# A change to a kernel

A Trainium2 kernel in raw Bass. Each change is traced through the code before it is run; then its result is given, and at the end why.

## The inputs

From the reference program:

~~~python
D_MODEL = 1024
BATCH = 1
SEQ = 256
DEPTH = 2
HEAD_DIM = 64
N_Q_HEADS = 8
N_KV_HEADS = 2
GQA_GROUP = N_Q_HEADS // N_KV_HEADS
ATTN_WIDTH = N_Q_HEADS * HEAD_DIM
KV_WIDTH = N_KV_HEADS * HEAD_DIM
QKV_COLS = ATTN_WIDTH + 2 * KV_WIDTH
CONV_WIDTH = D_MODEL - ATTN_WIDTH
IN_COLS = QKV_COLS + 3 * CONV_WIDTH
D_FF = 2752
BLOCK = 128
WINDOW = 128
N_BUCKETS = 32
MAX_DISTANCE = 128
GRID_W = 64
ROPE_THETA = 10000.0
SHORT_K = 3
HYENA_EMB = 33
HYENA_FILTER_WIDTH = 64
HYENA_MIN_DECAY = math.log(1e-2) / 0.3
HYENA_MAX_DECAY = math.log(1e-2) / 1.5
EPS = 1e-6
NEG_INF = -1e30
N_EVEN = (DEPTH + 1) // 2
N_ODD = DEPTH // 2
DEPTH_2 = 1
MEM_LEN = 256
LRU_WIDTH = 512
LRU_BLOCKS = 8
LRU_BLOCK = LRU_WIDTH // LRU_BLOCKS
CONV_WIDTH_2 = 4
LRU_C = 8.0
MLA_HEADS = 8
QK_NOPE = 64
QK_ROPE = 32
QK_HEAD = QK_NOPE + QK_ROPE
V_DIM = 64
Q_LORA = 256
KV_LORA = 128
MLA_WIDTH = MLA_HEADS * V_DIM
Q_BLOCK = 128
MIX_WIDTH = LRU_WIDTH + MLA_WIDTH
OFF_Y = LRU_WIDTH
MEM_HEADS = 4
def setup_inputs(seed=0):
    out = dict(first_inputs(seed))
    for name, value in second_inputs(seed + 1).items():
        if name != "x":
            out[name + "_2"] = value
    return out
def setup_inputs(seed=0):
    import zlib
    import numpy as np
    out = dict(_drawn_inputs(seed))
    spreads = {}
    factors = {'rel_table': 3.23,
     'norm_g': 3.282,
     'a_qk_g': 8.0,
     'a_sink': 8.0,
     'b_conv_b': 7.248,
     'c_qk_g': 8.0,
     'd_conv_b': 4.168,
     'd_f_b1': 4.389,
     'd_f_b2': 4.673,
     'd_f_b3': 3.906,
     'd_f_freq': 7.364,
     'lru_b_a_2': 64.0,
     'lru_b_i_2': 64.0,
     'q_a_norm_2': 2.679,
     'mla_q_norm_2': 3.827,
     'mla_k_norm_2': 2.885,
     'mem_attn_norm_2': 8.0,
     'mem_norm_2': 8.0,
     'mem_q_norm_2': 8.0,
     'mem_k_norm_2': 8.0,
     'ffn_conv_b_2': 64.0,
     'lru_conv_b_2': 3.65,
     'lru_out_norm_2': 4.334,
     'mla_out_norm_2': 4.944,
     'ffn_norm_2': 8.0}
    for name, (base, spread) in spreads.items():
        noise = np.random.default_rng([zlib.crc32(name.encode()), seed]).standard_normal(out[name].shape)
        drawn = base * np.exp(spread * noise) if base else spread * noise
        out[name] = __import__('jax').numpy.asarray(drawn.astype(out[name].dtype))
    for name, factor in factors.items():
        out[name] = (out[name] * factor).astype(out[name].dtype)
    return out
~~~

## The kernel

This version passes the check below. Parts that the changes do not touch are left out, as marked.

~~~python
import math
import numpy as np
import concourse.bass as bass
from concourse import mybir
ACT = mybir.ActivationFunctionType
ALU = mybir.AluOpType
AXX = mybir.AxisListType.X
F32 = mybir.dt.float32
F32R = mybir.dt.float32r
I32 = mybir.dt.int32
P = 128
S = 256
D = 1024
KD = D // P
HD = 64
NFF = 22
# ... lines 17 to 23 left out
PADL, PADR = 3, 3
# ... lines 25 to 33 left out
    at, out = 0, {}
# ... lines 35 to 38 left out
PARAM, N_PARAM = columns([
    ("b_mod", 144), ("norm_g", 48), ("a_qg", 1), ("a_kg", 1), ("c_qg", 1), ("c_kg", 1),
    ("sink", 8), ("bconv_w", 12), ("bconv_b", 4), ("dconv_w", 36), ("dconv_b", 12), ("skip", 4),
    ("f_b", 3), ("f_freq", 1), ("attn_norm", 8), ("lconv_w", 32), ("lconv_b", 8), ("l_ba", 8),
    ("l_bi", 8), ("l_lam", 8), ("qa_norm", 2), ("kva_norm", 1), ("mq_norm", 1), ("mk_norm", 1), ("mq_swap", 1), ("mk_swap", 1), ("mk_nope", 1),
    ("lru_norm", 4), ("mla_norm", 4), ("mem_attn_norm", 8), ("mem_norm", 8), ("memq_norm", 1),
# ... lines 45 to 51 stand in the diff
def mod_plan():
    slot = {i: i for i in range(HEAD_MODS)}
    slot.update({i: i % 4 for i in range(HEAD_MODS, 20)})
    slot.update({20: 0, 21: 4})
    slot.update({i: i % 4 for i in range(22, 34)})
    slot.update({i: 2 + i % 2 for i in range(34, 48)})
    ffns, rows = {}, {}
# ... lines 59 to 108 left out
ITEMS, UNITS = stream_plan()
# ... lines 110 to 127 left out
    def mark(self, family, *key, n=1):
        self.now[family] = self.now.get(family, 0) + n
        assert (family, key) not in self.found, (family, key)
        self.found[family, key] = self.now[family]
        return self.sem(family), n
    def at(self, family, *key):
        if self.known is not None:
            return self.sem(family), self.known[family, key]
        return self.sem(family), 1
def build(nc, stream, param_d, const_d, bias_d, filter_d, x_d, mem_d, pos_d, c_d, out_d, known):
    sig = Signals(nc, known)
    mark, at = sig.mark, sig.at
    def sb(name, cols, dt=F32):
# ... lines 141 to 144 left out
    par, con = sb("par", N_PARAM), sb("con", N_CONST)
# ... lines 146 to 155 left out
    PR = sb("PR", NPROJ * PW)[:, :].rearrange("p (c t) -> p c t", t=PW)
    pr_flat = PR.rearrange("p c t -> p (c t)")
    scr = sb("scr", 2 * ITEM)
    knorm, cond = sb("knorm", 8), sb("cond", D)
    modv = sb("modv", 144)
    adav = sb("adav", 2 * 3 * 16)[:, :].rearrange("p (i k c) -> p i k c", k=2, c=8)
    SG, GH, GL = chunks("SG", 2), chunks("GH", 2, F32R), chunks("GL", 2, F32R)
    hstd = sb("hstd", S)
# ... lines 164 to 166 left out
    V = att[:, 2048:3072].rearrange("p (t n) -> p t n", t=2)
    small = sb("small", 57)
    rates = sb("rates", 48)
    tmp = chunks("tmp", 2)
# ... lines 171 to 173 left out
    bank = [nc.alloc_psum_tensor(f"bank{b}", [P, 512], F32)[:, :] for b in range(8)]
# ... lines 175 to 183 left out
    lat = kf_flat[:, 0:4 * S].rearrange("p (c t) -> p c t", t=S)
    def prm(name, i=0, n=1, rows=P):
        a = PARAM[name][0] + i
        return par[0:rows, a:a + n]
    def cst(name, i=0, n=None, rows=P):
        a, w = CONST[name]
        return con[0:rows, a + i:a + i + (w if n is None else n)]
    def bst(name, rows=P):
# ... lines 192 to 196 left out
    ones = cst("ones")
    ident = cst("ident")
# ... lines 199 to 212 left out
        last = {}
        for u, (_, item, _) in enumerate(UNITS):
# ... lines 215 to 228 left out
    def raw(u):
        _, item, col = UNITS[u]
        return slot(item)[:, col:col + UNIT]
    def part(which, u, k, m=P):
# ... lines 233 to 239 left out
        return modv[:, a:a + 8]
    in_done = {8 * (3 * l + i) + 5: (l, i) for l in range(2) for i in range(3)}
    gate_done = {8 * (3 * l + i) + 7: (l, i) for l in range(2) for i in range(3)}
# ... lines 243 to 249 stand in the diff
    for l in range(2):
        for i in range(3):
            a, b = ada(l, i)
            NORMS["sub", l, i] = dict(src=X, n=KD, gain=a, shift=b, at=0)
    NORMS["attn2"] = dict(src=X, n=KD, gain=prm("attn_norm", 0, 8), shift=None, at=0)
    NORMS["ckv"] = dict(src=PR[:, 10:11, body], n=1, gain=prm("kva_norm"), shift=None, out=lat[:, 2:3, :], second=1)
    NORMS["lru"] = dict(src=PR[:, 4:8, body], n=4, gain=prm("lru_norm", 0, 4), shift=None, at=0,
# ... lines 257 to 263 left out
    def norm_sq(k, c):
        N = NORMS[k]
        return N["sq"][c] if "sq" in N else SQ[:, 4 * N.get("second", 0) + c, :]
    def norm_rstd(k):
        N = NORMS[k]
        return N["rstd"] if "rstd" in N else tmp[:, N.get("second", 0), :]
    def norm_stat(k):
        N = NORMS[k]
        e = N.get("second", 0)
        return N["stat"] if "stat" in N else bank[4 if k == "lru" else 6][:, e * S:(e + 1) * S]
    def normed(k, c):
        return ("normed" if "out" in NORMS[k] else "norm_low"), k, c
    def qk_chunks(n):
        return [PR[:, j, body] for j in range(n)]
    q96 = [MIX[0:96, h, :] for h in range(8)]
    k96_pairs = [PR[0:96, j:j + 2, body] for j in (12, 14, 16, 8)]
    k96 = [k96_pairs[h // 2][:, h % 2, :] for h in range(8)]
    q_rate = {a: rates[:, 0:2 * n].rearrange("p (t h) -> p h t", t=2) for a, n in (("m", 8), ("e", 4))}
# ... lines 282 to 298 stand in the diff
        return dict(q=PR[lo:lo + HD, h // 2, body], k=PR[lo:lo + HD, 4 + h // 4, body],
                    v=[V[:, t, HD * (h // 4):HD * (h // 4) + HD] for t in range(2)])
    def mla_head(h):
        return dict(q=q96[h], k=k96[h], v=[V[:, t, 64 * h:64 * h + 64] for t in range(2)])
    def mem_head(h):
        return dict(q=PR[:, h, body], k=MK[h], v=[MV[:, t, P * h:P * h + P] for t in range(2)])
    ATT = {
# ... lines 306 to 310 left out
    def score_bank(a, h):
        banks = ATT[a].get("score_banks", (4, 5))
# ... lines 313 to 320 left out
    def att_bank(a, c):
        banks = ATT[a].get("banks", (0, 1, 2, 3))
        return banks[c % len(banks)]
    def turn_bank(a, h):
        banks = ATT[a].get("turn", (6, 7))
# ... lines 326 to 378 left out
    def first_unit(name):
        return UNIT_AT[name, 0]
# ... lines 381 to 392 left out
    with nc.Block() as block:
        @block.sync
        def _(sp):
            sp.dma_start(cond[:, :], c_d.partition_broadcast(P)).then_inc(*mark("c_in", n=16))
            sp.dma_start(par[:, :], param_d).then_inc(*mark("par_in", n=16))
            for name, n in ITEMS:
# ... lines 399 to 424 left out
                if name == ("ffn", 0, 3):
                    sp.dma_start(con[:, 2 * P:N_CONST], const_d[:, 2 * P:N_CONST]).then_inc(*mark("con_in", n=16))
# ... lines 427 to 456 left out
        def _(pe):
            reader = {}
            def take(b, *who):
                if b in reader:
                    pe.wait_ge(*at(*reader[b]))
                reader[b] = who
# ... lines 463 to 488 left out
            def ffn(f):
# ... lines 490 to 525 left out
                def head_up(b, units):
# ... lines 527 to 533 left out
                    for a, u in units:
                        pe.wait_ge(*at(*low_of(u)))
                        for k in range(KD):
                            pe.matmul(b[:, a * S:(a + 1) * S], part(WL, u, k), XH[:, k, :], start=False, stop=False,
                                      skip_group_check=True)
# ... lines 539 to 545 left out
                def down(c):
# ... lines 547 to 551 left out
                    if c == NFF - 1 and f == 4:
                        pe.wait_ge(*at(*low_of(u)))
                        for m in range(KD):
                            for w, x in ((WH, GH), (WH, GL), (WL, GH)):
                                last = pe.matmul(out(m), part(w, u, m), x[:, c % 2, :], start=False, stop=(w is WL),
                                                 skip_group_check=True)
                            last.then_inc(*mark("ffn_out", f, m))
                        return
                    if c == NFF - 1:
# ... lines 561 to 563 left out
                        for m in range(KD):
                            before = pe.matmul(out(m), part(WL, p, m), GH[:, (c - 1) % 2, :], start=False, stop=False,
                                               skip_group_check=True)
                            if m == KD - 1:
                                before.then_inc(*mark("ffn_down", f, c - 1))
                            for w, x in ((WH, GH), (WH, GL), (WL, GH)):
                                last = pe.matmul(out(m), part(w, u, m), x[:, c % 2, :], start=False, stop=(w is WL),
                                                 skip_group_check=True)
# ... lines 572 to 581 left out
                    for m in range(KD):
                        if c == 0 and m % 2 == 0:
                            take(m // 2, "x_added", f"ffn{f}", m + 1)
                        pe.matmul(out(m), part(WH, u, m), GH[:, c % 2, :], start=(c == 0 and m % 2 == 0), stop=False,
                                  skip_group_check=True)
# ... lines 587 to 590 left out
                    for m in range(KD):
                        last = pe.matmul(out(m), part(WL, u, m), GH[:, c % 2, :], start=False, stop=False,
                                         skip_group_check=True)
# ... lines 594 to 637 left out
            def projection(name, high, low, order=None):
# ... lines 639 to 641 left out
                def passes(j, parts, ks=None, last_ks=True):
                    u = UNIT_AT[name, j // per]
                    blk, b = (j % per) * kc, proj_bank(name, j)
                    for p in parts:
# ... lines 646 to 652 left out
                        for k in (ks or range(kc)):
                            if j == 0 and p != "lh":
                                pe.wait_ge(*at(*(high(k) if p == "hh" else low(k))))
                            last = pe.matmul(bank[b][:, 0:S], part(w, u, blk + k), x[:, k, :],
                                             start=(opens and k == (ks or [0])[0]), stop=(p == parts[-1] and k == kc - 1),
                                             skip_group_check=True)
# ... lines 659 to 668 left out
            def unit(name, passes, j):
                passes(j, ["hh", "hl", "lh"]).then_inc(*mark("product", name, j))
            def proj(name, high, low, between=lambda j: None, groups=by_chunk):
                passes = projection(name, high, low, [k for g in groups for k in g or ()])
                proj_first(name, passes, groups)
                for j in range(2, PROJ[name]["n"]):
                    unit(name, passes, j)
# ... lines 676 to 700 stand in the diff
                    b = SWAP_BANK[k][i % len(SWAP_BANK[k])]
                    take(b, "turned_sin", k, j)
                    pe.wait_ge(*at("head_normed", k, j))
                    pe.matmul(bank[b][0:r, 0:S], swap, HEADS[k]["src"][j], start=True, stop=True)\
                        .then_inc(*mark("swapped", k, j))
            def attention(a, waits, fill=lambda h, k: None, lead=lambda: None):
                A = ATT[a]
# ... lines 708 to 826 left out
            for l in range(2):
# ... lines 828 to 833 left out
                proj(f"wout{l}", lambda k: ("mixed", a, k) if k < 4 else ("high_conv", l, k - 4),
                     lambda k: ("low_att", a, k) if k < 4 else ("low_conv", l, k - 4), between=norm_follows(("sub", l, 2)),
                     groups=((4, 5, 6, 0, 1, 2), (7, 3)))
# ... lines 837 to 842 left out
            uk = m[:, 2048:2560].rearrange("p (h n) -> p h n", h=8)
            uv = m[:, 2560:3072]
# ... lines 845 to 850 left out
            def q_pair(p):
# ... lines 852 to 855 left out
                for i in range(2):
                    cols = slice(i * S, (i + 1) * S)
                    for k in range(2):
                        last = pe.matmul(bank[4 + p][:, cols], uq[:, k, 2 * p + i, :], PR[:, 8 + k, body], start=(k == 0),
# ... lines 860 to 877 stand in the diff
                for t in range(2):
                    for k in range(2):
                        pe.matmul(bank[6][:, 16 + t:17 + t], lat[:, k, t * P:(t + 1) * P], ones[:, 0:1], start=(k == 0), stop=(k == 1))
            def q_stats(p):
                pe.wait_ge(*at("q_squared", p))
                for t in range(2):
                    for h in (2 * p, 2 * p + 1):
                        last = pe.matmul(bank[6][:, 8 * t + h:8 * t + h + 1], SQ[0:96, h, t * P:(t + 1) * P], ones[0:96, 0:1],
                                         start=True, stop=True)
# ... lines 887 to 909 stand in the diff
                    for c in range(4):
                        take(c, "lru_gate", d, g, c)
                        pe.wait_ge(*at("lru_in", d, c))
                        pe.matmul(bank[c][:, 0:S], w[:, d, g, c, :], LRU[d]["X"][:, c, :], start=True, stop=True)\
                            .then_inc(*mark("lru_product", d, g, c))
            def memory_value(i):
                u = UNIT_AT["wmv", i]
                for which, x, what in ((WH, MH, "high"), (WH, ML, None), (WL, MH, "low")):
                    if what:
                        pe.wait_ge(*(at("high", u) if what == "high" else at(*low_of(u))))
                    for t in range(2):
                        if i == 0 and what == "high":
                            take(t, "mv_copied", t)
                        for k in range(2):
                            kk = 2 * i + k
                            last = pe.matmul(bank[t], x[:, kk, t * P:(t + 1) * P], part(which, u, k, 512),
                                             start=(kk == 0 and what == "high"), stop=(kk == 7 and what == "low"),
                                             skip_group_check=True)
                last.then_inc(*mark("mv_used", i))
            def win2_and_attention():
# ... lines 930 to 937 left out
                unit("win2", passes, 5)
                for j in range(6, 10):
                    unit("win2", passes, j)
                for p in range(4):
                    q_pair(p)
# ... lines 943 to 960 stand in the diff
                def lead():
                    unit("wmk", memory, 0)
                    unit("wmk", memory, 1)
                def fill(h, k):
                    if (h, k) in ((0, 2), (1, 1)):
                        unit("wmk", memory, 2 + h)
                    if (h, k) in ((4, 1), (5, 1)):
                        memory_value(h - 4)
                attention("m", lambda h: [("rotated", h // 2), ("head_normed", "mk", h // 2), ("v_copied", 1)], fill=fill, lead=lead)
                memory_value(2)
                take(4, "stat_log", "lru")
# ... lines 972 to 994 left out
        def _(act):
            rstd_read, hstd_read = [], []
            sq_read, cursor = [], [0, 0]
            def split_to(last):
                while cursor[0] <= min(last, len(UNITS) - 1):
                    u = cursor[0]
                    act.wait_ge(*landed(UNITS[u][1]))
                    if u >= PARTS:
                        act.wait_ge(*at(*unit_used(u - PARTS)))
                    act.activation(part_all(WH, u), raw(u), ACT.Copy).then_inc(*mark("high", u))
                    cursor[0] += 1
            def load_table(func):
                act.activation(small[:, 24:25], prm("eps"), func).then_inc(*mark("table", cursor[1]))
# ... lines 1008 to 1013 left out
            def begin_squares(k):
                N = NORMS[k]
# ... lines 1016 to 1018 left out
            def square(k, c, waits):
                for w in waits(c):
                    act.wait_ge(*at(*w))
                act.activation(norm_sq(k, c), NORMS[k]["src"][:, c, :], ACT.Square).then_inc(*mark("squared", k, c))
            def load_rates():
                act.preload_act_table_set("natural_log_exp_and_others")
            def root(k):
                N = NORMS[k]
                act.wait_ge(*at("stat_sum", k))
                width = {2: 256, 1: 128, 4: 512, 8: 1024}[N["n"]]
# ... lines 1029 to 1035 left out
                act.activation(norm_rstd(k), norm_rstd(k), ACT.Exp, scale=-0.5).then_inc(*mark("stat_root", k))
            def highs(k):
                N = NORMS[k]
# ... lines 1039 to 1054 left out
            def ffn(f):
                split_to(up_units(f, 0)[1])
                for c in range(NFF):
                    act.wait_ge(*at("ffn_up", f, c))
                    if f == 4:
                        if c >= 2:
                            act.wait_ge(*at("g32", 4, c - 2))
                        for a in range(2):
                            col = a * NFF + c
                            last = act.activation(guc[:, c % 2, a, :], bank[4 + c % 2][:, a * S:(a + 1) * S], ACT.Identity,
                                                  bias=prm("fconv_b", col), scale=prm("fconv_w", 2 * NFF + col))
# ... lines 1066 to 1081 left out
            def start_step(c):
# ... lines 1083 to 1087 left out
                if c == 14:
                    act.wait_ge(*at("lam_abs"))
                    act.activation(rates[:, 0:8], rates[:, 32:40], ACT.Exp, scale=-1.0).then_inc(*mark("lam_exp"))
            def filter_step(c):
# ... lines 1092 to 1104 left out
                if c == 16:
                    act.wait_ge(*at("knorm_sum"))
                    act.activation(knorm[:, 4:8], bank[6][:, 0:4], ACT.Sqrt, bias=prm("eps")).then_inc(*mark("knorm_root"))
                if c in (17, 18):
                    spectrum(0, c - 17)
            def spectrum(a, f):
                act.wait_ge(*at("spectrum_sum", a, f))
                act.activation(KF[:, a, f, :], bank[SPECTRUM_BANK[a][f]], ACT.Copy).then_inc(*mark("spectrum", a, f))
            def copies(name, dst, ahead=PARTS - 1, between=lambda j: None):
# ... lines 1114 to 1116 left out
                for j in range(n):
                    if j % 2 == 0:
                        act.wait_ge(*at("product", name, j))
                        act.activation(dst(j), src_of(name, j), ACT.Copy).then_inc(*mark("act_copied", name, j))
                    split_to(min(u0 + j + PARTS, u0 + n - 1 + ahead))
                    between(j)
            def win1_copies():
                u0 = first_unit("win1")
                split_to(u0)
                for j in range(6):
                    if j == 4:
                        first_keys("win1")
                    else:
                        act.wait_ge(*at("product", "win1", j))
                        act.activation(proj_dst("win1", j), src_of("win1", j), ACT.Copy).then_inc(*mark("act_copied", "win1", j))
# ... lines 1132 to 1141 left out
            def first_keys(name):
                act.wait_ge(*at("product", name, 4))
                act.activation(PR[0:64, 4, body], src_of(name, 4)[0:64], ACT.Copy)
                act.activation(PR[64:P, 4, body], src_of(name, 4)[0:64], ACT.Copy).then_inc(*mark("act_copied", name, 4))
# ... lines 1146 to 1149 left out
            def middle_tap(j):
                i = WIN1_ORDER[j] - 6
                act.wait_ge(*at("product", "win1", j))
                act.activation(short_dst(j), src_of("win1", j), ACT.Identity, bias=prm("dconv_b", i),
                               scale=prm("dconv_w", 12 + i)).then_inc(*mark("middle_tap", j))
            def win1_with_head(h):
                units = {0: 13, 1: 14, 2: 15, 4: 16, 6: 17}
                if h == 2:
                    for t in range(2):
                        act.wait_ge(*at("z_turned", t))
                        act.activation(ZT[:, t, :], bank[CONV_BANK[t]], ACT.Copy).then_inc(*mark("z_copied", t))
# ... lines 1161 to 1163 left out
                if h == 3:
                    for c in range(4):
                        act.activation(VH[:, c, :], X1[:, c, :], ACT.Copy, scale=prm("skip", c)).then_inc(*mark("skipped", c))
# ... lines 1167 to 1182 left out
            def win0_copy(j):
                act.wait_ge(*at("product", "win0", j))
                act.activation(proj_dst("win0", j), src_of("win0", j), ACT.Copy).then_inc(*mark("act_copied", "win0", j))
# ... lines 1186 to 1209 left out
            def head_squares(k, waits):
                N = HEADS[k]
# ... lines 1212 to 1214 left out
                    act.wait_ge(*at(*w))
                sq_read.append(("head_sum", k))
                for j, s in enumerate(N["src"]):
# ... lines 1218 to 1233 stand in the diff
                ahead = len(A.get("score_banks", (4, 5)))
                def exps(h):
                    i = slot_of(a, h)
# ... lines 1237 to 1240 left out
                    if A["sink"]:
                        act.activation(stat_cols("sink", i), neg, ACT.Exp, bias=prm("sink", h)).then_inc(*mark("sink_exped", a, h))
                    for t in range(2):
                        src = sc[:, h % 2, t, :] if A["sink"] else bank[score_bank(a, h)][:, t * S:(t + 1) * S]
                        scale = 1.0 if A["sink"] else q_rate[a][:, h, t:t + 1] if a in q_rate else A["scale"]
                        last = act.activation(pr[i][:, t, :], src, ACT.Exp, bias=neg[:, t:t + 1], scale=scale, accum_out=den[:, t:t + 1])
                    last.then_inc(*mark("exped", a, h))
                def leave(h):
                    per = P // A["dv"]
                    if h % per == per - 1:
# ... lines 1251 to 1253 left out
                        act.activation(o, att_out(a, c), ACT.Copy).then_inc(*mark("mixed", a, c))
# ... lines 1255 to 1270 left out
            act.activation(cond[:, :], cond[:, :], ACT.Silu).then_inc(*mark("cond"))
# ... lines 1272 to 1290 left out
            act.activation(norm_rstd("mem"), norm_stat("mem"), ACT.Ln, bias=prm("eps"), scale=1.0 / D).then_inc(*mark("stat_log", "mem"))
            act.wait_ge(*at("stat_log", "mem"))
            act.activation(norm_rstd("mem"), norm_rstd("mem"), ACT.Exp, scale=-0.5).then_inc(*mark("stat_root", "mem"))
            def gates(d):
                for g in range(2):
                    for c in range(4):
                        act.wait_ge(*at("lru_product", d, g, c))
                        act.activation(LRU[d]["R" if g == 0 else "I"][:, c, :], bank[c][:, 0:S], ACT.Sigmoid,
                                       bias=prm("l_ba" if g == 0 else "l_bi", 4 * d + c)).then_inc(*mark("lru_gate", d, g, c))
            def rated(func, d, c, o, what):
                act.activation(o, LRU[d]["R"][:, c, :], func, scale=rates[:, 40 + 4 * d + c:41 + 4 * d + c]).then_inc(*mark(what, d, c))
            def evict(j):
# ... lines 1303 to 1305 left out
                if j < 2:
                    act.activation(lat[:, j, :], src, ACT.Square).then_inc(*mark("cq_squared", j))
                    act.activation(proj_dst("win2", j), src, ACT.Copy, scale=prm("qa_norm", j)).then_inc(*done)
                elif 4 <= j < 8:
                    act.activation(proj_dst("win2", j), src, ACT.Copy)
                    act.activation(LRU[0]["X"][:, c, :], src, ACT.Identity, bias=prm("lconv_b", c), scale=prm("lconv_w", 12 + c))
                    act.activation(LRU[1]["X"][:, c, :], src, ACT.Identity, bias=prm("lconv_b", 4 + c), scale=prm("lconv_w", 16 + c))\
                        .then_inc(*done)
                else:
                    act.activation(proj_dst("win2", j), src, ACT.Copy).then_inc(*done)
                if j == 2:
                    squares("ckv", lambda c: [("act_copied", "win2", 2)])
# ... lines 1318 to 1335 stand in the diff
                if j == 4:
                    highs("mem")
                if j == 10:
# ... lines 1339 to 1344 left out
                if j == 11:
# ... lines 1346 to 1348 left out
                    act.activation(rates[:, 0:16], rates[:, 0:16], ACT.Ln).then_inc(*mark("q_log"))
                    act.wait_ge(*at("q_log"))
                    act.activation(rates[:, 0:16], rates[:, 0:16], ACT.Exp, scale=-0.5).then_inc(*mark("q_root"))
# ... lines 1352 to 1365 left out
            def with_head(h):
# ... lines 1367 to 1381 left out
                if h == 3:
                    for d in range(2):
                        act.wait_ge(*at("lru_var", d))
                        act.activation(LRU[d]["A"], LRU[d]["A"], ACT.Sqrt, scale=-1.0).then_inc(*mark("lru_mult", d))
# ... lines 1386 to 1395 left out
            def memory_key(j):
                act.wait_ge(*at("product", "wmk", j))
                act.activation(MK[j], src_of("wmk", j), ACT.Copy).then_inc(*mark("act_copied", "wmk", j))
# ... lines 1399 to 1409 left out
            for t in range(2):
                act.wait_ge(*at("mv_used", 3))
                act.activation(MV[:, t, :], bank[t], ACT.Copy).then_inc(*mark("mv_copied", t))
# ... lines 1413 to 1415 left out
            for j in range(4):
                act.wait_ge(*at("product", "wmq", j))
                act.activation(SQ[:, j, :], src_of("wmq", j), ACT.Square).then_inc(*mark("e_squared", j))
                act.activation(proj_dst("wmq", j), src_of("wmq", j), ACT.Copy, scale=prm("memq_norm")).then_inc(*mark("act_copied", "wmq", j))
# ... lines 1420 to 1422 left out
            act.activation(rates[:, 0:8], bank[6][:, 0:8], ACT.Ln, bias=prm("eps"), scale=1.0 / P).then_inc(*mark("e_log"))
            act.wait_ge(*at("e_log"))
            act.activation(rates[:, 0:8], rates[:, 0:8], ACT.Exp, scale=-0.5).then_inc(*mark("e_root"))
# ... lines 1426 to 1429 left out
        def _(pool):
# ... lines 1431 to 1456 left out
                        step(pool.tensor_tensor(h, h, LRU[1]["I"][:, c, :], ALU.add))
# ... lines 1458 to 1464 left out
        def _(dve):
            steps, cursor = [0], [0]
            def link(ins):
                steps[0] += 1
                ins.then_inc(*mark("dve_step", steps[0]))
                dve.wait_ge(*at("dve_step", steps[0]))
            def split_to(last):
                while cursor[0] <= min(last, len(UNITS) - 1):
                    u = cursor[0]
                    if low_engine(u) == "dve":
                        dve.wait_ge(*at("high", u))
                        dve.tensor_tensor(part_all(WL, u), raw(u), part_all(WH, u).bitcast(F32), ALU.subtract)\
                            .then_inc(*mark("low_dve", u))
                    cursor[0] += 1
# ... lines 1479 to 1489 left out
            def norm_parts_of(k, between=None):
                N = NORMS[k]
# ... lines 1492 to 1499 left out
            def norm_scale(k, chunks):
                N = NORMS[k]
                for c in chunks:
                    o = N["out"][:, c, :] if "out" in N else norm_sq(k, c)
                    dve.scalar_tensor_tensor(o, N["src"][:, c, :], N["gain"][:, c:c + 1], norm_rstd(k),
                                             ALU.mult, ALU.mult).then_inc(*mark(*scaled(k, c)))
            def norm_lows(k):
                N = NORMS[k]
# ... lines 1508 to 1560 left out
            def ffn(f):
                split_to(up_units(f, 0)[1])
                for c in range(NFF):
# ... lines 1564 to 1584 left out
                    dve.tensor_tensor(G32, SG[:, c % 2, :], second, ALU.mult).then_inc(*mark("g32", f, c))
# ... lines 1586 to 1694 left out
                dve.tensor_copy(mh[:, 4 + c, :], MIX[:, 4 + c, :]).then_inc(*mark("high_conv", l, c))
                dve.wait_ge(*at("high_conv", l, c))
                dve.tensor_tensor(ml[:, 4 + c, :], MIX[:, 4 + c, :], mh[:, 4 + c, :].bitcast(F32), ALU.subtract)\
                    .then_inc(*mark("low_conv", l, c))
# ... lines 1699 to 1707 stand in the diff
                for i, j in list(enumerate(order))[first:first + n]:
                    s = HEADS[k]["src"][j]
                    dve.wait_ge(*at("swapped", k, j))
                    t = tmp[0:r, i % 2, :]
# ... lines 1712 to 1716 left out
            def attention(a, between=lambda h: None, after=lambda h: None, lead=lambda: None):
                A = ATT[a]
# ... lines 1719 to 1729 left out
                            ins = dve.scalar_tensor_tensor(sc[:, h % 2, t, :], b[:, t * S:(t + 1) * S], A["scale"],
                                                           rel[:, h, P * t:P * t + S][:, ::-1], ALU.mult, ALU.add)
# ... lines 1732 to 1740 left out
                            ins = dve.tensor_scalar(neg, mx, -A["scale"], None, ALU.mult)
# ... lines 1742 to 1776 left out
            dve.wait_ge(*at("cond"))
# ... lines 1778 to 1913 left out
            def lru_convs(c):
                dve.wait_ge(*at("act_copied", "win2", 4 + c))
                for k in range(1, 4):
                    for d in range(2):
                        o = LRU[d]["X"][:, c, :]
                        first, tap = (3 - k, 3 - k) if d == 0 else (PADL + k, k)
# ... lines 1920 to 1925 left out
            def q_rope(p):
                dve.wait_ge(*at("q_squared", p))
                gs = par[96:P, PARAM["mq_swap"][0]:PARAM["mq_swap"][0] + 1]
                for i in range(2):
                    cols = slice(i * S, (i + 1) * S)
                    dve.scalar_tensor_tensor(SG[64:96, i, :], bank[4 + p][96:P, cols], gs, mrope[96:P, 1, :], ALU.mult, ALU.mult)
                    ins = dve.scalar_tensor_tensor(q96[2 * p + i], bank[4 + p][0:96, cols], prm("mq_norm", rows=96), mrope[0:96, 0, :],
                                                   ALU.mult, ALU.mult)
# ... lines 1934 to 1943 left out
            for j in range(12):
# ... lines 1945 to 1947 left out
                if j in (1, 2):
                    norm_scale("mem", range(4 * j - 4, 4 * j))
                if j == 4:
# ... lines 1951 to 1962 stand in the diff
            for t in range(2):
                ins = dve.tensor_scalar(rates[:, 8 * t:8 * t + 8], sums[:, 8 * t:8 * t + 8], q_eps[:, t:t + 1], None, ALU.add)
            ins.then_inc(*mark("q_var"))
            dve.wait_ge(*at("q_root"))
# ... lines 1967 to 1972 stand in the diff
            def gated_input(d):
                L = LRU[d]
                dve.wait_ge(*at("lru_gate", d, 1, 3))
                link(dve.tensor_tensor(L["I"], L["I"], L["X"], ALU.mult))
# ... lines 1977 to 2029 left out
def put(out, table, name, value, i=0):
    value = np.asarray(value)
    a = table[name][0] + i
    out[:value.shape[0], a:a + value.shape[1]] = value
def constants():
    con = np.zeros((P, N_CONST), np.float32)
# ... lines 2036 to 2051 stand in the diff
    put(con, CONST, "swap", swap)
    put(con, CONST, "krswap", np.roll(np.eye(32), 16, 1))
    t, f = np.arange(S), np.arange(S)
    ang = np.pi * ((2 * f[None, :] + 1) * t[:, None] % 1024) / 512.0
    put(con, CONST, "cf", tiled(np.cos(ang)))
    put(con, CONST, "sf", tiled(np.sin(ang)))
# ... lines 2058 to 2062 left out
    rows = (np.arange(P) % 64) // 2
# ... lines 2064 to 2086 left out
def lay_out(i):
    f = {k: np.asarray(v) for k, v in i.items()}
    par = np.zeros((P, N_PARAM), np.float32)
# ... lines 2090 to 2092 left out
    for n, src in (("a", "a_qk_g"), ("c", "c_qk_g")):
# ... lines 2094 to 2096 left out
    for name, src in (("bconv_w", "b_conv_w"), ("bconv_b", "b_conv_b"), ("dconv_w", "d_conv_w"), ("dconv_b", "d_conv_b"),
                      ("skip", "d_skip"), ("attn_norm", "attn_norm_2"), ("lconv_w", "lru_conv_w_2"),
                      ("lconv_b", "lru_conv_b_2"), ("l_ba", "lru_b_a_2"), ("l_bi", "lru_b_i_2"), ("l_lam", "lru_lambda_2"),
                      ("qa_norm", "q_a_norm_2"), ("kva_norm", "kv_a_norm_2"), ("lru_norm", "lru_out_norm_2"),
                      ("mla_norm", "mla_out_norm_2"), ("mem_attn_norm", "mem_attn_norm_2"), ("mem_norm", "mem_norm_2"),
                      ("memq_norm", "mem_q_norm_2"), ("memk_norm", "mem_k_norm_2"), ("ffn_norm", "ffn_norm_2"),
# ... lines 2103 to 2109 left out
    for name, src in (("mq_swap", "mla_q_norm_2"), ("mk_swap", "mla_k_norm_2")):
# ... lines 2111 to 2117 left out
    con, bi, fi = constants()
# ... lines 2119 to 2126 left out
    def ffn(n, w1, w3, w2):
# ... lines 2128 to 2130 left out
        for j in range(NFF + 1):
            rows = [a[:, j].reshape(P, -1), b[:, j].reshape(P, -1)] if j < NFF else []
# ... lines 2133 to 2147 left out
        for g, src in enumerate(("lru_w_a_2", "lru_w_i_2")):
# ... lines 2149 to 2175 left out
    for _ in range(2):
# ... lines 2177 to 2184 left out
~~~

## The check

Each version is built for the chip and then run in the instruction-level simulator with its race detector on. The run must end, and the outputs must be finite and agree with the reference within bounds. A version can fail by a data race, a semaphore race, a deadlock, NaN or inf, wrong values, a read of memory that it has not written, or a refusal by the build. The simulator fills memory that was never written with NaN and refuses most reads of bytes that still belong to an earlier tile. The race detector takes semaphore waits and drains, with what follows from them, as order. Queue order serves between TensorE's matmuls and transposes, except in the row-tile case below; on another engine it does not order a compute instruction's write after an earlier compute instruction's read, whatever the distance. It also counts as data races, when nothing orders them, two engines on one PSUM bank and 32-partition quadrant, reads included; two matmuls from different row tiles of one tiling mode into one bank and quadrant; and two Pool instructions in which different Q7 cores both read or both write the same 16 partitions, the cores being counted from each operand's start partition. A wait on an engine's compute instruction covers its earlier compute instructions. Most reads of SBUF or PSUM bytes last written under another tensor's name are refused, padding included.

## Change 1, to the kernel above

~~~diff
--- before.py
+++ after.py
@@ -45,7 +45,7 @@
     ("memk_norm", 1), ("ffn_norm", 8), ("fconv_w", 3 * 2 * NFF), ("fconv_b", 2 * NFF),
     ("eps", 1), ("inv", 1), ("halfpi", 1)])
 CONST, N_CONST = columns([
-    ("ones", P), ("ident", P), ("ind2", 8 * 16), ("ind1", 8 * 16), ("indt", 8 * P), ("swap", P), ("krswap", 32),
+    ("ones", P), ("ident", P), ("ind2", 64), ("ind1", 64), ("indt", 4 * P), ("swap", P), ("krswap", 32),
     ("cf", 2 * S), ("sf", 2 * S), ("ci", 2 * S), ("si", 2 * S), ("cos", S), ("sin", S)])
 BIAS, N_BIAS = columns([("rel_table", 8), ("onehot", 512), ("mask", 512)])
 FILTER, N_FILTER = columns([("z", S), ("w1", 64), ("w2", 64), ("w3", 64), ("w4", 1024), ("decay", 2 * 512)])
@@ -243,7 +243,7 @@
     memt = scr[:, 4 * S:(4 + KD) * S].rearrange("p (c t) -> p c t", t=S)
     body = slice(PADL, PADL + S)
     MK = [PR[:, 10, body], PR[:, 11, body], SG[:, 0, :], SG[:, 1, :]]
-    k_sq = [x.rearrange("p (c t) -> p c t", t=S) for x in (cond[:, 0:512], cond[:, 512:1024])] + [SG, tmp]
+    k_sq = [cond[:, S * p:S * (p + 1)] for p in range(4)]
     def ada(l, i):
         return adav[:, 3 * l + i, 0, :], mod_cols(l, i, 0)
     NORMS = {}
@@ -282,17 +282,33 @@
     q_neg = {a: rates[:, 16:16 + 2 * n].rearrange("p (t h) -> p h t", t=2) for a, n in (("m", 8), ("e", 4))}
     q_eps = rates[:, 32:34]
     kr = tmp[64:96, 0, :]
+    key_bank, value_bank = (4, 5, 0, 1), (7, 3)
+    def key_pair(p):
+        return bank[key_bank[p]][:, 0:S]
     HEADS = {
-        "a": dict(rows=P, width=64, src=qk_chunks(6), gain=[prm("a_qg")] * 4 + [prm("a_kg")] * 2, ind="ind2", base=0),
-        "c": dict(rows=P, width=64, src=qk_chunks(6), gain=[prm("c_qg")] * 4 + [prm("c_kg")] * 2, ind="ind2", base=0),
-        "mk": dict(rows=96, width=96, src=k96, base=64, stat=7),
-        "memk": dict(rows=P, width=P, src=MK, gain=[prm("memk_norm")] * 4, ind="ind1", base=64, stat=7),
+        "a": dict(rows=P, width=64, src=qk_chunks(6), gain=[prm("a_qg")] * 4 + [prm("a_kg")] * 2, ind="ind2",
+                  banks=(4, 5, 6, 7), sums=bank[6][:, 0:S], stat=6),
+        "c": dict(rows=P, width=64, src=qk_chunks(6), gain=[prm("c_qg")] * 4 + [prm("c_kg")] * 2, ind="ind2",
+                  banks=(4, 5, 6, 7), sums=bank[6][:, 0:S], stat=6),
+        "mk": dict(rows=96, width=96, src=k96, banks=(4, 5, 6, 7), sums=bank[4][:, 0:S], stat=4),
+        "memk": dict(rows=P, width=P, src=MK, gain=[prm("memk_norm")] * 4, ind="ind1",
+                     banks=(4, 5, 7), sums=bank[7][:, 0:S], stat=7),
     }
     def head_sq(k, j):
         N = HEADS[k]
         return SQ[0:N["rows"], j, :]
-    def head_bank(k, j):
-        return bank[HEADS[k].get("bank", 4) + j // 2]
+    def head_place(k, j):
+        banks = HEADS[k]["banks"]
+        return j % len(banks), j // len(banks)
+    def head_rows(k, j):
+        g, _ = head_place(k, j)
+        return slice(32 * g, 32 * (g + 1))
+    def last_spread(k, j):
+        n = len(HEADS[k]["banks"])
+        return j + n if j + n < len(HEADS[k]["src"]) else j
+    def spread_out(k, j):
+        g, i = head_place(k, j)
+        return bank[HEADS[k]["banks"][g]][0:HEADS[k]["rows"], i * S:(i + 1) * S]
     ROPES = {"c": (cst("cos"), cst("sin"), cst("swap"), P)}
     def gqa_head(h):
         lo = HD * (h % 2)
@@ -676,25 +692,26 @@
                     between(j)
             def head_sum(k):
                 N = HEADS[k]
-                r, n, o = N["rows"], len(N["src"]), N["base"]
-                b = N.get("stat", 6)
-                take(b, "head_log", k)
+                n, groups = len(N["src"]), len(N["banks"])
+                take(N["stat"], "head_log", k)
                 pe.wait_ge(*at("head_squared", k))
                 for j in range(n):
-                    last = pe.matmul(bank[b][o:o + 16, 0:S], cst(N["ind"], 16 * j, 16, r), head_sq(k, j),
-                                     start=(j == 0), stop=(j == n - 1))
+                    first = 30 - 2 * head_place(k, j)[1] if N["ind"] == "ind2" else 31 - head_place(k, j)[1]
+                    last = pe.matmul(N["sums"][head_rows(k, j)], cst(N["ind"], first, 32), head_sq(k, j),
+                                     start=(j < groups), stop=(j + groups >= n), skip_group_check=True)
                 last.then_inc(*mark("head_sum", k))
             def head_spread(k):
                 N = HEADS[k]
-                r, o = N["rows"], N["base"]
                 pe.wait_ge(*at("head_rstd", k))
                 for j in range(len(N["src"])):
-                    b = head_bank(k, j)
-                    if j % 2 == 0:
-                        take(N.get("bank", 4) + j // 2, "head_normed", k, j + 1)
-                    a = CONST["indt"][0] + P * j
-                    pe.matmul(b[0:r, (j % 2) * S:(j % 2 + 1) * S], con[o:o + 16, a:a + r], hstd[o:o + 16, :],
-                              start=True, stop=True).then_inc(*mark("head_spread", k, j))
+                    g, i = head_place(k, j)
+                    if i == 0:
+                        take(N["banks"][g], "head_normed", k, last_spread(k, j))
+                    pe.matmul(spread_out(k, j), spreader(head_rows(k, j), i if N["ind"] == "ind2" else 2 + i),
+                              hstd[head_rows(k, j), :], start=True, stop=True).then_inc(*mark("head_spread", k, j))
+            def spreader(rows, which, m=P):
+                a = CONST["indt"][0] + P * which
+                return con[rows, a:a + m]
             def rope(k):
                 cos, sin, swap, r = ROPES[k]
                 for i, j in enumerate(ROPE_ORDER[k]):
@@ -860,18 +877,13 @@
                                          stop=(k == 1))
                 last.then_inc(*mark("q_product", p))
             def k_pair(p):
-                take(4 + p % 2, "k_copied", p)
+                take(key_bank[p], "k_even", p)
                 if p == 0:
                     pe.wait_ge(*at("normed", "ckv", 0))
-                for i in range(2):
-                    cols = slice(i * S, (i + 1) * S)
-                    last = pe.matmul(bank[4 + p % 2][0:64, cols], uk[:, 2 * p + i, :], lat[:, 2, :], start=True, stop=True)
-                last.then_inc(*mark("k_product", p))
+                pe.matmul(key_pair(p), uk[:, 2 * p:2 * p + 2, :], lat[:, 2, :], start=True, stop=True).then_inc(*mark("k_product", p))
             def values(t):
-                take(7, "v_copied", t)
-                if t == 0:
-                    pe.wait_ge(*at("normed", "ckv", 0))
-                pe.matmul(bank[7], lat[:, 2, t * P:(t + 1) * P], uv, start=True, stop=True).then_inc(*mark("v_product", t))
+                take(value_bank[t], "v_copied", t)
+                pe.matmul(bank[value_bank[t]], lat[:, 2, t * P:(t + 1) * P], uv, start=True, stop=True).then_inc(*mark("v_product", t))
             def cq_stats():
                 take(6, "q_var")
                 pe.wait_ge(*at("cq_squared", 1))
@@ -887,23 +899,28 @@
                 if p == 3:
                     last.then_inc(*mark("q_stat"))
             def k_sums():
-                take(7, "head_log", "mk")
+                take(4, "head_log", "mk")
+                pe.wait_ge(*at("k_odd", 0))
                 pe.wait_ge(*at("k_squared", 3))
                 pe.wait_ge(*at("kr_squared"))
-                for h in range(8):
-                    pe.matmul(bank[7][64:80, 0:S], cst("ind1", 16 * h, 16, 64), k_sq[h // 2][0:64, h % 2, :], start=(h == 0), stop=False)
-                pe.matmul(bank[7][64:80, 0:S], ones[0:32, 0:16], lat[0:32, 3, :], start=False, stop=True)\
-                    .then_inc(*mark("head_sum", "mk"))
+                sums = HEADS["mk"]["sums"]
+                for p in range(4):
+                    pe.matmul(sums[32 * p:32 * (p + 1)], cst("ind2", 30, 32), k_sq[p], start=True, stop=False, skip_group_check=True)
+                for p in range(4):
+                    last = pe.matmul(sums[32 * p:32 * (p + 1)], ones[0:32, 0:32], lat[0:32, 3, :], start=False, stop=True,
+                                     skip_group_check=True)
+                last.then_inc(*mark("head_sum", "mk"))
             def k_spread():
                 pe.wait_ge(*at("head_rstd", "mk"))
-                for h in range(8):
-                    b = 4 + h // 2
-                    if h % 2 == 0:
-                        take(b, "head_normed", "mk", h // 2)
-                    a = CONST["indt"][0] + P * h
-                    ins = pe.matmul(bank[b][0:96, (h % 2) * S:(h % 2 + 1) * S], con[64:80, a:a + 96], hstd[64:80, :], start=True, stop=True)
-                    if h % 2 == 1:
-                        ins.then_inc(*mark("head_spread", "mk", h))
+                pe.wait_ge(*at("k_odd", 3))
+                for i in range(2):
+                    for p in range(4):
+                        if i == 0:
+                            take(4 + p, "head_normed", "mk", p)
+                        rows = slice(32 * p, 32 * (p + 1))
+                        ins = pe.matmul(bank[4 + p][0:96, i * S:(i + 1) * S], spreader(rows, 2 + i, 96), hstd[rows, :], start=True, stop=True)
+                        if i == 1:
+                            ins.then_inc(*mark("head_spread", "mk", 2 * p + 1))
             def lru_products(d):
                 pe.wait_ge(*landed(("lru", 0)))
                 for g in range(2):
@@ -943,18 +960,14 @@
                 lru_products(0)
                 lru_products(1)
                 unit("win2", passes, 10)
-                k_pair(0)
-                k_pair(1)
+                for p in range(4):
+                    k_pair(p)
                 cq_stats()
-                q_stats(0)
-                q_stats(1)
                 values(0)
-                k_pair(2)
-                q_stats(2)
-                k_pair(3)
-                q_stats(3)
                 values(1)
                 k_sums()
+                for p in range(4):
+                    q_stats(p)
                 unit("win2", passes, 11)
                 k_spread()
                 memory = projection("wmk", *norm_parts("mem"))
@@ -1218,16 +1231,15 @@
                     last = act.activation(head_sq(k, j), s, ACT.Square)
                 last.then_inc(*mark("head_squared", k))
             def head_root(k):
-                o = HEADS[k]["base"]
+                n = 32 * len(HEADS[k]["banks"])
                 act.wait_ge(*at("head_sum", k))
                 for w in hstd_read[-1:]:
                     act.wait_ge(*at(*w))
                 hstd_read.append(("head_spread", k, len(HEADS[k]["src"]) - 1))
-                a = PARAM["eps"][0]
-                act.activation(hstd[o:o + 16, :], bank[HEADS[k].get("stat", 6)][o:o + 16, 0:S], ACT.Ln, bias=par[o:o + 16, a:a + 1],
+                act.activation(hstd[0:n, :], HEADS[k]["sums"][0:n], ACT.Ln, bias=prm("eps", rows=n),
                                scale=1.0 / HEADS[k]["width"]).then_inc(*mark("head_log", k))
                 act.wait_ge(*at("head_log", k))
-                act.activation(hstd[o:o + 16, :], hstd[o:o + 16, :], ACT.Exp, scale=-0.5).then_inc(*mark("head_rstd", k))
+                act.activation(hstd[0:n, :], hstd[0:n, :], ACT.Exp, scale=-0.5).then_inc(*mark("head_rstd", k))
             def attention(a, between=lambda h: None):
                 A = ATT[a]
                 n = len(A["heads"])
@@ -1318,18 +1330,17 @@
                 if j == 3:
                     act.wait_ge(*at("act_copied", "win2", 3))
                     act.activation(lat[0:32, 3, :], PR[0:32, 11, body], ACT.Square).then_inc(*mark("kr_squared"))
-            def pair(p, rows):
-                return bank[4 + p % 2][0:rows, :].rearrange("p (h t) -> p h t", h=2)
             def keys_and_values():
                 for p in range(4):
                     act.wait_ge(*at("k_product", p))
-                    act.activation(k_sq[p][0:64], pair(p, 64), ACT.Square).then_inc(*mark("k_squared", p))
-                    act.activation(k96_pairs[p][0:64], pair(p, 64), ACT.Copy, scale=prm("mk_nope", rows=64)).then_inc(*mark("k_copied", p))
+                    act.activation(k_sq[p], key_pair(p), ACT.Square).then_inc(*mark("k_squared", p))
+                for p in range(4):
+                    act.activation(k96_pairs[p][0:64, 0, :], key_pair(p)[0:64], ACT.Copy).then_inc(*mark("k_even", p))
+                for t in range(2):
+                    act.wait_ge(*at("v_product", t))
+                    act.activation(V[:, t, :], bank[value_bank[t]], ACT.Copy).then_inc(*mark("v_copied", t))
+                for p in range(4):
                     rated(ACT.Tanh, 0, p, LRU[0]["A"][:, p, :], "lru_tanh")
-                    if p % 2 == 1:
-                        t = p // 2
-                        act.wait_ge(*at("v_product", t))
-                        act.activation(V[:, t, :], bank[7], ACT.Copy).then_inc(*mark("v_copied", t))
             u0 = first_unit("win2")
             split_to(u0)
             for j in range(12):
@@ -1699,9 +1710,8 @@
             def head_scale(k):
                 N = HEADS[k]
                 for j, s in enumerate(N["src"]):
-                    dve.wait_ge(*at("head_spread", k, j | 1))
-                    dve.scalar_tensor_tensor(s, s, N["gain"][j], head_bank(k, j)[0:N["rows"], (j % 2) * S:(j % 2 + 1) * S],
-                                             ALU.mult, ALU.mult).then_inc(*mark("head_normed", k, j))
+                    dve.wait_ge(*at("head_spread", k, last_spread(k, j)))
+                    dve.scalar_tensor_tensor(s, s, N["gain"][j], spread_out(k, j), ALU.mult, ALU.mult).then_inc(*mark("head_normed", k, j))
             def rope(k, first=0, n=8):
                 cos, sin, _, r = ROPES[k]
                 order = ROPE_ORDER[k]
@@ -1951,12 +1961,18 @@
                     key_rope()
                 if j == 5:
                     norm("ckv")
+                if j == 4:
+                    q_gain = prm("mq_norm", rows=96)
+                    link(dve.tensor_tensor(q_gain, q_gain, prm("mk_nope", rows=96), ALU.mult))
                 if 5 <= j < 9:
                     lru_convs(j - 5)
                 if j == 8:
                     norm_lows("mem")
             for p in range(4):
                 q_rope(p)
+            for p in range(4):
+                dve.wait_ge(*at("k_squared", p))
+                dve.tensor_copy(k96_pairs[p][0:64, 1, :], key_pair(p)[64:P]).then_inc(*mark("k_odd", p))
             dve.wait_ge(*at("q_stat"))
             sums = bank[6]
             link(dve.tensor_scalar(q_eps, sums[:, 16:18], 96 * EPS / 256, 96 * EPS * EPS, ALU.mult, ALU.add))
@@ -1967,6 +1983,8 @@
             link(dve.tensor_scalar(rates[:, 16:32], rates[:, 0:16], -1.0, None, ALU.mult))
             for p in range(4):
                 dve.wait_ge(*at("kr_copied", p))
+                dve.wait_ge(*at("k_even", p))
+                dve.wait_ge(*at("k_odd", p))
                 dve.wait_ge(*at("head_spread", "mk", 2 * p + 1))
                 dve.tensor_tensor(k96_pairs[p], k96_pairs[p], bank[4 + p][0:96, :].rearrange("p (h t) -> p h t", h=2), ALU.mult)\
                     .then_inc(*mark("head_normed", "mk", p))
@@ -2036,16 +2054,16 @@
     bi, fi = np.zeros((32, N_BIAS), np.float32), np.zeros((P, N_FILTER), np.float32)
     put(con, CONST, "ones", np.ones((P, P)))
     put(con, CONST, "ident", np.eye(P))
-    ind2, ind1 = np.zeros((P, 8, 16)), np.zeros((P, 8, 16))
-    for j in range(8):
-        ind2[:64, j, 2 * j] = ind2[64:, j, 2 * j + 1] = 1
-        ind1[:, j, j] = 1
-    put(con, CONST, "ind2", ind2.reshape(P, -1))
-    put(con, CONST, "ind1", ind1.reshape(P, -1))
-    indt = np.zeros((P, 8 * P))
-    indt[:16] = ind2.transpose(2, 1, 0).reshape(16, -1)
-    indt[64:80] = ind1.transpose(2, 1, 0).reshape(16, -1)
-    put(con, CONST, "indt", indt)
+    ind2, ind1 = np.zeros((P, 64)), np.zeros((P, 64))
+    ind2[:64, 30] = ind2[64:, 31] = 1
+    ind1[:, 31] = 1
+    put(con, CONST, "ind2", ind2)
+    put(con, CONST, "ind1", ind1)
+    indt = np.zeros((4, 32, 4, P))
+    for i in range(2):
+        indt[:, 2 * i, i, :64] = indt[:, 2 * i + 1, i, 64:] = 1
+        indt[:, i, 2 + i] = 1
+    put(con, CONST, "indt", indt.reshape(P, -1))
     swap = np.zeros((P, P))
     for i in range(0, P, 2):
         swap[i + 1, i], swap[i, i + 1] = -1, 1
~~~

### Trace

1. Hunk list.
- CONST: `ind2` and `ind1` become 64 columns and `indt` becomes 512.
- `k_sq`: four `cond` slices.
- HEADS: `banks`, `sums` and `stat`, plus helpers and `key_bank`/`value_bank`.
- PE `head_sum`/`head_spread`: quadrant sums, row-tile spreads, bank 7 new for a and c.
- `k_pair`/`values`: banks 4, 5, 0, 1 and 7, 3.
- `k_sums`/`k_spread`: sums move to bank 4.
- Call order: all key pairs, then values, sums, `q_stats`.
- ACT `head_root` and `keys_and_values`: new `k_even`, no `k_copied`.
- DVE `head_scale`, gain product at j == 4, `k_odd`, extra waits.
- `constants`: new tables.

2. Do the sliding indicators hit the right rows? `ind2[:64, 30] = ind2[64:, 31] = 1`. For a, n=6 and groups=4. j=0 gives g=0, i=0, window 30..61, so rows 0 and 1 of quadrant 0. j=4 gives g=0, i=1, first=28, window 28..59, so rows 2 and 3. j=5 does the same in quadrant 1. `start=(j < groups)` opens each quadrant once and `stop` is true for j=2..5. The PSUM page of the Trainium skill gives the zero region as bank × quadrants written, so j=1's start leaves quadrant 0 alone. For memk, three groups: j=3 gives g=0, i=1, first=30, and column 31 lands on row 1. All windows stay inside 64 columns.

3. Spread tables. `indt[:, 2*i, i, :64] = indt[:, 2*i+1, i, 64:] = 1` matches rows 2i and 2i+1, and `indt[:, i, 2+i] = 1` matches row i for ind1 and mk. Reshaping (4,32,4,P) puts row 32g+r, column P·which+c, which is what `con[rows, a:a+m]` reads.

4. Does `hstd` hold unwritten rows or infinities? `head_root` writes 0:n with n=128 (a, c, mk) or 96 (memk), and spreads read only those rows. Each sum matmul writes all 32 rows of its quadrant, zeros included. Ln(0+eps) is finite and Exp gives about 1000, later multiplied by zero. No NaN arises.

5. Row tiles: spread j uses stationary rows 32g. Could two row tiles hit one bank? Bank is `banks[g]`, one bank per g, and i=1 uses the same g. In `k_spread`, p maps to bank 4+p in both passes. In `k_sums`, K=128 then K=32, both starting at row 0, so no two row tiles of one mode meet. Column starts 0, 32, 64 and 96 are legal.

6. DVE reading while PE still writes the same bank: `head_scale` waits on `last_spread(k, j)`. j=0 waits for spread 4, j=1 for 5, j=2 and 3 for themselves, j=4 for 4. `take(N["banks"][g], "head_normed", k, last_spread(k, j))` makes the next writer wait for the last reader. The sums bank (6, or 7 for memk) is reused for a spread only after `head_log`, through `take`. Bank 7 for a and c also goes through `take`; its earlier users there are partly left out.

7. `k_pair`: stationary `uk[:, 2*p:2*p+2, :]` is 128 × (2·64), so 128 output rows: the even head at 0..63, the odd at 64..127, each 256 columns. p=0 and 1 take banks 4 and 5, as before. p=2 takes bank 0 after `("lru_gate", 1, 1, 0)`. Could ACT be stuck in `keys_and_values` before that gate? The old `k_product` 0 also followed `lru_products(1)`, whose second g needs `lru_gate 1,0,c`; so `gates(1)`, one whole function, already ran earlier. No cycle.

8. Two readers per key bank: ACT Square (all rows), ACT `k_even` (rows 0:64), DVE `k_odd` (rows 64:P). DVE waits `k_squared` p, so Square is finished, and `k_even` and `k_odd` touch different quadrants, which the PSUM page permits at once. `take` records only `k_even`. Bank 4's next writer, `k_sums`, adds `k_odd` 0. Banks 5, 0 and 1: `k_spread` waits `k_odd` 3, covering 1 and 2 as well.

9. Between them stands `unit("win2", passes, 11)`. If its bank were 0 or 1, `k_odd` 2 or 3 would be unordered against it. `proj_bank` is left out. If it were bank 3, `take` would wait `v_copied` 1. ACT reaches that before evicting product 11, because the old PE order already needed `k_squared` 3 ahead of unit 11. No printed line puts it on 0 or 1.

10. `values` lost its wait on `normed ckv`; `k_pair(0)` earlier on PE still has it. Bank 7's reader is unchanged at that point. `values(1)` remains the last user of the weight item, so a slot release keeps its place.

11. Destinations: `k96_pairs` p=3 is PR 8 and 9, which `q_pair` reads as `PR[:, 8 + k, body]`. ACT's `k_even` follows the wait for `k_product` 3, after all `q_pair` matmuls on PE. DVE's `k_odd` 3 waits `k_squared` 3, itself after that product. `cond` was already fully overwritten by p=0 and 1, on rows 0:64; the other rows have the same readers.

12. `k_sums` values: `k_sq[p]` gives row 32p+i the squares of head 2p+i; `ones[0:32, 0:32]` adds the rope squares to every row. Width 96 scales it. `lat[0:32, 3, :]` is guarded by `kr_squared`.

13. DVE cycle check: `q_rope` ×4, `k_odd` ×4, then `q_stat`. `k_sums` needs `k_odd` 0 and precedes `q_stats`; `k_odd` needs only `k_squared`. Bank 6 in `k_spread` waits `q_var`, which follows `q_stat`. No loop. The final multiply waits `k_even`, `k_odd`, `kr_copied` and spread 2p+1, marked in order 1, 3, 5, 7.

14. Folded gain: `q_gain *= mk_nope` over 96 rows, in place, behind `link`, before `q_rope`. The query squares come from raw banks, so only the dot product changes, and nope gains commute. Rows 64:96 must be 1, otherwise the rope cosine term is scaled wrongly. The layout line is left out. HEADS "mk" carries rows=96, and the separate `mk_norm`/`mk_swap` columns serve the rope part, which fits ones there, though it is not proof.

15. Weighing: no race, cycle or unwritten read follows from the printed lines. Among the dependencies that stay unseen are rows 64:96 of `mk_nope` (wrong values if not 1) and the bank of win2 chunk 11 (a race if 0 or 1). The riskiest new access is DVE's odd-key read of banks 0, 1, 4 and 5, closed by `pe.wait_ge(*at("k_odd", 3))` and `k_odd` 0. The forecast is a pass, with wrong values next.

Verdict before the run: it passes the check (chance of passing: 73 in 100).

### Result

The version passed the check. It also gave the right result on a Trainium2 chip.

## Why change 1 passed

A near version failed with a data race:

~~~text
PsumBankConflict: PSUM bank conflict (core 0): DVE READ(bank4) and the earlier PE WRITE(bank4) both use PSUM bank 4, partitions 0-31, and nothing orders them: the earlier instruction is PE instruction #1861 and engine DVE is only synchronized with PE instructions through #1857.
Prior Instruction I-2620 :  PE Matmult out=[dt.float32@bank4_set+256:[[512, 128], [1, 256]]] in=[dt.float32@hstd_set:[[256, 32], [1, 256]], dt.float32@con_set+512:[[3616, 32], [1, 128]]] start_tensor_calc=True stop_tensor_calc=True tile_size=(32, 128) tile_position=(0, 0)  update:S[head_spread]++1
[cut]
~~~

From that version to this one (the hunks that bear on the fault; 8 others are left out):

~~~diff
--- before.py
+++ after.py
@@ -304,4 +304,7 @@
         g, _ = head_place(k, j)
         return slice(32 * g, 32 * (g + 1))
+    def last_spread(k, j):
+        n = len(HEADS[k]["banks"])
+        return j + n if j + n < len(HEADS[k]["src"]) else j
     def spread_out(k, j):
         g, i = head_place(k, j)
@@ -1709,5 +1711,5 @@
                 N = HEADS[k]
                 for j, s in enumerate(N["src"]):
-                    dve.wait_ge(*at("head_spread", k, j))
+                    dve.wait_ge(*at("head_spread", k, last_spread(k, j)))
                     dve.scalar_tensor_tensor(s, s, N["gain"][j], spread_out(k, j), ALU.mult, ALU.mult).then_inc(*mark("head_normed", k, j))
             def rope(k, first=0, n=8):
~~~

The easiest place to break is the spread, which now returns to a bank only after writing the others. For "a" and "c", six chunks over `banks=(4, 5, 6, 7)` put j=0 and j=4 both in bank 4, four matmuls apart. DVE must not read chunk 0 while PE is still to write chunk 4.

`dve.wait_ge(*at("head_spread", k, last_spread(k, j)))` holds it: j=0 waits for spread 4, j=1 for 5.

The near version waited on `at("head_spread", k, j)`. Its message names exactly that pair. The PE write is `bank4_set+256`, the second half, with `con_set+512`: `indt` starts at 128+128+64+64 = 384, so 512 is block 1, chunk 4 of an `ind2` head. PE instruction #1861 is that spread and #1857, four earlier, is spread 0. Whether the head is "a" or "c" the message does not say.

The earlier kernel placed neighbours j and j+1 in one bank and waited on `j | 1`.

The deciding rule is in the message and the check: two engines on one PSUM bank and quadrant need an order. The Trainium skill's PSUM page adds that disjoint columns still collide on the chip. The chip run gave the right result.

The trace in hindsight. The forecast was right. Step 6 decided it: it worked out `last_spread` for j=0 to 4 and saw that DVE waits for the bank's last spread, though step 15 named the odd-key read as riskiest instead.



Step 9 rested on the left-out `proj_bank`, and step 14 on the left-out layout of `mk_nope`; step 6 left earlier users of bank 7 unseen. The pass shows no conflict in the run from win2 chunk 11 or from bank 7, and results within bounds with the folded gain. The printed lines alone still do not show the bank of chunk 11 or the values in rows 64:96.

To carry over. When outputs sharing a PSUM bank are no longer issued next to each other, recompute for each reader on another engine the last write to that bank and quadrant that does not itself wait for the reader, and check that its wait covers that write and not only the write of its own columns.
